# A change to a kernel

A Trainium2 kernel in raw Bass. Each change is traced through the code before it is run; then its result is given, and at the end why.

## The inputs

From the reference program:

~~~python
D_MODEL = 2048
BATCH = 1
SEQ = 256
DEPTH = 1
MIX_WIDTH = D_MODEL
MLA_WIDTH = D_MODEL // 2
HGRN_WIDTH = MIX_WIDTH - MLA_WIDTH
MLA_HEADS = 8
MLA_V_DIM = MLA_WIDTH // MLA_HEADS
MLA_NOPE_DIM = 128
MLA_ROPE_DIM = 64
MLA_Q_RANK = D_MODEL // 4
MLA_KV_RANK = D_MODEL // 8
ROPE_BASE = 10000.0
Q_BLOCK = 128
HGRN_HEADS = 8
HGRN_KEY_DIM = 128
HGRN_VAL_DIM = HGRN_WIDTH // HGRN_HEADS
HGRN_QK_WIDTH = HGRN_HEADS * HGRN_KEY_DIM
HGRN_CHUNK = 64
D_FF = 4 * D_MODEL
NORM_EPS = 1e-6
N_MOD = 6
IN_WIDTH = MLA_Q_RANK + MLA_KV_RANK + MLA_ROPE_DIM + 3 * HGRN_QK_WIDTH + 2 * HGRN_WIDTH
GRID_W = 64
WIN_R = 8
WIN_C = 16
ATTN_HEADS = 8
HEAD_DIM = 128
D_ATTN = ATTN_HEADS * HEAD_DIM
D_CONV = D_MODEL // 2
CONV_WIDTH = 31
CONV_PAD = CONV_WIDTH // 2
D_FF_2 = -(-8 * D_MODEL // (3 * 256)) * 256
EPS = 1e-6
IN_SPLITS = [D_ATTN, D_ATTN, D_ATTN, D_CONV, D_CONV, D_MODEL, D_MODEL]
N_IN = sum(IN_SPLITS)
_drawn_inputs = setup_inputs
def setup_inputs(seed=0):
    out = dict(first_inputs(seed))
    for name, value in second_inputs(seed + 1).items():
        if name != "x":
            out[name + "_2"] = value
    return out
def setup_inputs(seed=0):
    import zlib
    import numpy as np
    out = dict(_drawn_inputs(seed))
    spreads = {}
    factors = {'post_mix_g': 2.77,
     'pre_mlp_g': 2.831,
     'post_mlp_g': 2.819,
     'q_norm_g': 8.0,
     'kv_norm_g': 5.683,
     'hgrn_norm_g': 12.739,
     'hgrn_lb_logits_fwd': 3.093,
     'hgrn_lb_logits_bwd': 3.414,
     'rpb_2': 2.677,
     'conv_ln_b_2': 3.74,
     'b_dw_2': 2.782}
    for name, (base, spread) in spreads.items():
        noise = np.random.default_rng([zlib.crc32(name.encode()), seed]).standard_normal(out[name].shape)
        drawn = base * np.exp(spread * noise) if base else spread * noise
        out[name] = __import__('jax').numpy.asarray(drawn.astype(out[name].dtype))
    for name, factor in factors.items():
        out[name] = (out[name] * factor).astype(out[name].dtype)
    return out
~~~

## The kernel

This version passes the check below. Parts that the changes do not touch are left out, as marked.

~~~python
from contextlib import ExitStack
import numpy as np
import concourse.bass as bass
from concourse import mybir
F32 = mybir.dt.float32
F32R = mybir.dt.float32r
I32 = mybir.dt.int32
U8 = mybir.dt.uint8
ALU = mybir.AluOpType
ACT = mybir.ActivationFunctionType
AX = mybir.AxisListType
P = 128
T = 256
D = 2048
DT = D // P
HEADS = 8
# ... lines 17 to 19 left out
NW = 512
SLOTS = 4
MW = 1024
# ... lines 23 to 25 left out
WIDTH = [2 * P * n for n in PAIRS]
PIECE_ROWS = [4 // n for n in PAIRS]
# ... lines 28 to 37 left out
Q_RANK, KV_RANK, ROPE = 512, 256, 64
# ... lines 39 to 48 left out
ROUND_TAPS = 10, 4, 17
TWO_PI = 2 * np.pi
# ... lines 51 to 55 left out
COLUMN, _at = {}, 0
for _name, _rows in VECTORS:
    COLUMN[_name] = _at
# ... lines 59 to 65 stand in the diff
STRIPS = P // STRIP
def constants():
    c = np.zeros((P, C_COLS), np.float32)
# ... lines 69 to 83 stand in the diff
    masks = np.zeros((P, 2, len(LEVELS), P // 2), np.int32)
    for n, m in enumerate(LEVELS):
        blocks = np.arange(P).reshape(-1, 2, m)
# ... lines 87 to 89 left out
    return c, masks.reshape(P, -1)
# ... lines 91 to 103 left out
        self.w, self.act, self.row_tile, self.row_tiles = w, act, row_tile, row_tiles
        self.col0, self.width, self.tiles, self.out, self.kind = col0, width, tiles, out, kind
        self.step, self.tmp = step, tmp
# ... lines 107 to 109 left out
class Phase:
    def __init__(self, name, iters, body, side=(), outer=False):
        self.name, self.iters, self.body, self.side = name, iters, body, list(side)
        self.chunks = [(b, k0, kn) for b, (lin, _, _) in enumerate(body) for k0, kn in lin.chunks]
        if outer:
            self.chunks.sort(key=lambda c: c[1])
        self.n_chunks = len(self.chunks)
        self.n_panels = len(body)
        self.slot_uses = [sum(j % SLOTS == s for j in range(self.n_chunks)) for s in range(SLOTS)]
def sides(pieces, chunks):
    return [(j, *piece) for j, piece in zip(chunks, pieces, strict=True)]
# ... lines 121 to 143 left out
def build(nc, d, out):
    ctx = ExitStack()
    with ctx:
        at = [-(-nc.sbuf_base // 32) * 32]
        SBUF_END = nc.sbuf_usable_end
        def place(name, shape, dt, offset=None):
            size = int(np.prod(shape[1:])) * {F32: 4, F32R: 4, I32: 4, U8: 1}[dt]
            size = -(-size // 32) * 32
            if offset is None:
                offset = at[0]
                at[0] += size
            assert offset + size <= SBUF_END, (name, offset, size)
            return nc.alloc_sbuf_tensor_at(name, shape, dt, offset=offset)
# ... lines 157 to 164 left out
        x_tok = place("x_tok", [P, 2, D], F32)
        acts_at = at[0]
        acts = place("acts", [P, DT, 2, T], F32R)
# ... lines 168 to 174 stand in the diff
        silu_c = place("silu_c", [P, 2 * DT], F32)
        mods = place("mods", [P, N_MOD * DT], F32)
        gains = place("gains", [P, DT], F32)
        lb = place("lb", [P, 4, HEADS], F32)
        ring = place("ring", [P, 4, T], F32)
# ... lines 180 to 183 left out
        square = ring[:, 0:2, :].rearrange("p k t -> p (k t)")
# ... lines 185 to 193 left out
        size_tile = T * 4
        ps = ctx.enter_context(nc.psum_tensor("ps", [P, 8, 512], F32))
# ... lines 196 to 206 left out
        lat = place("lat", [P, 6, 2, T], F32R, x_at)
# ... lines 208 to 210 left out
        q1 = place("q1", [P, HEADS, 2, T], F32, big)
        att_out = place("att_out", [P, HEADS, 2, T], F32R, big)
        kv1 = place("kv1", [P, HEADS, 2, T], F32, big + 16 * size_tile)
        kf = place("kf", [P, HEADS, T], F32, big + 16 * size_tile)
        kb = place("kb", [P, HEADS, T], F32, big + 24 * size_tile)
        v1_tok = place("v1_tok", [P, 2, HEADS, P], F32, big + 32 * size_tile)
# ... lines 217 to 223 stand in the diff
        ang = place("ang", [P, 3, T], F32, big + 90 * size_tile)
        pos_i = place("pos_i", [P, T], I32, big + 93 * size_tile)
        prob1 = place("prob1", [P, 2, T], F32, big + 88 * size_tile)
        prob1_t = place("prob1_t", [P, 2, 2, T], F32, big + 90 * size_tile)
# ... lines 228 to 233 stand in the diff
        ff_half = D_FF // 2 // P
        ff1 = place("ff1", [P, ff_half, 2, T], F32R, big)
        y_2 = place("y_2", [P, 2, D], F32, big + 2 * ff_half * size_tile)
# ... lines 237 to 241 left out
        heads_2 = place("heads_2", [P, 2, HEADS, T], F32R, big)[:].rearrange("p two h t -> p h two t")
# ... lines 243 to 259 left out
        def lin(*a, **k):
            return Linear(*a, **k)
        in_q = lin(w_in, acts, width=NW, step=NW, kind="tokens_raw", out=q_tok)
        in_kv = lin(w_in, acts, col0=Q_RANK, width=KV_RANK + ROPE, step=NW, kind="tokens_raw", out=kv_tok)
        l_q, l_f, l_b, l_g = (lin(w_in, acts, col0=832 + 1024 * i, out=o)
# ... lines 265 to 272 stand in the diff
        w_or = lin(d["w_out"][0], acts[:, HEADS:], row_tile=HEADS, row_tiles=HEADS, width=NW, step=NW,
                   kind="tokens_add")
        up = [lin(d["w_up"][0], acts, col0=h * D_FF // 2, out=ff1, kind="relu2", tmp=tmp1 if h else tmp_up)
              for h in range(2)]
        down = [lin(d["w_down"][0], ff1, row_tile=h * ff_half, row_tiles=ff_half, width=NW, step=NW,
                    kind="tokens_add" if h else "tokens_part") for h in range(2)]
        in_2 = lin(d["w_in_2"][0], acts, out=pr2)
        in_v = lin(d["w_in_2"][0], acts, col0=2 * HEADS * P, width=NW, step=NW, kind="tokens_raw",
                   out=v2_tok[:].rearrange("p s h d -> p s (h d)"))
        att_o = lin(d["w_attn_o_2"][0], heads_2, row_tiles=8, out=gate2[:, 0:16, :], kind="gated", tmp=tmp2)
        conv_o = lin(d["w_conv_o_2"][0], acts[:, 8:16], row_tiles=8, out=gate2[:, 0:16, :],
                     kind="gated_add", tmp=tmp2)
        out_2 = lin(d["w_out_2"][0], acts, width=NW, step=NW, kind="tokens")
        gate_l = lin(d["w_gate_up_2"][0], acts, out=None, kind="gate", tmp=tmp3)
        up_l = lin(d["w_gate_up_2"][0], acts, col0=ug, out=ff2, kind="up", tmp=tmp3)
        down2 = lin(d["w_down_2"][0], ff2, row_tiles=D_FF2 // P, width=NW, step=NW, kind="tokens")
        gate_a, shift_m, scale_m = ([(s, r, i) for r in range(DT) for i in range(D // MW)] for s in (2, 3, 4))
# ... lines 290 to 296 stand in the diff
            Phase("in_hg", 1, [(l_g, i, 0) for i in range(4)], sides(scale_m[0:6], range(1, 7))),
            Phase("w_oa", 1, [(w_oa, i, 0) for i in range(4)], sides(scale_m[6:22], sorted([*range(4, 16), 5, 6, 8, 9]))),
            Phase("w_or", 1, [(w_or, i, 0) for i in range(4)], sides(scale_m[22:32], range(10))),
            Phase("up_0", 8, [(up[0], 0, 2), (up[0], 1, 2)], sides([(5, r, i) for r in range(2) for i in range(2)], (1, 3, 5, 7))),
            Phase("down_0", 1, [(down[0], i, 0) for i in range(4)]),
            Phase("up_1", 8, [(up[1], 0, 2), (up[1], 1, 2)]),
            Phase("down_1", 1, [(down[1], i, 0) for i in range(4)]),
            Phase("in_c", 4, [(in_2, 12, 2), (in_2, 13, 2)]),
            Phase("in_qk", 4, [(in_2, 0, 2), (in_2, 1, 2)]),
            Phase("in_v2", 1, [(in_v, i, 0) for i in range(2)]),
            Phase("in_g", 1, [(in_2, 20 + i, 0) for i in range(16)]),
            Phase("att_o", 1, [(att_o, i, 0) for i in range(panels)]),
            Phase("conv_o", 1, [(conv_o, i, 0) for i in range(panels)]),
            Phase("out_2", 1, [(out_2, i, 0) for i in range(4)]),
            Phase("gate_up", D_FF2 // CW, [(gate_l, 0, 1), (up_l, 0, 1)]),
            Phase("down_2", 1, [(down2, i, 0) for i in range(D // NW)]),
# ... lines 313 to 334 left out
        def freed(ph, it, j, first):
            if j >= SLOTS:
                return chunk_seq(ph, it, j - SLOTS) + 1
            if first:
                before = ph.last_before[j % SLOTS]
# ... lines 340 to 468 left out
        const_set, cols_turned, cols_moved, x_parked = map(
# ... lines 470 to 472 left out
        c_sig, c_silu = map(sem, ("c_sig", "c_silu"))
        lb_diff, lb_sig, f_sig, lb_done, f_done, k_done, ksum_done, q_done = map(
            sem, ("lb_diff", "lb_sig", "f_sig", "lb_done", "f_done", "k_done", "ksum_done", "q_done"))
        diag_mm, diag_moved = map(sem, ("diag_mm", "diag_moved"))
        ho_stat, ln_stat = Count(sem("ho_stat")), Count(sem("ln_stat"))
        level_mm, level_selected, level_updated, off_mm, off_moved = map(
# ... lines 479 to 486 stand in the diff
            sem, ("bias_landed", "bias_mm", "bias_done", "cb_sig", "z_done", "conv_step"))
        ln_mm, ln_mean, ln_center, ln_sq, ln_norm, ln_sig, gates_sig = map(
            sem, ("ln_mm", "ln_mean", "ln_center", "ln_sq", "ln_norm", "ln_sig",
                  "gates_sig"))
        gate_ready, out_stored = map(sem, ("gate_ready", "out_stored"))
# ... lines 492 to 494 left out
        def _(sp):
            sp.dma_start(consts[:, :], d["consts"]).then_inc(loads, 16)
            for dst, src in vector_loads(d, v_rows, early=True):
                sp.dma_start(dst, src).then_inc(loads, 16)
# ... lines 499 to 514 left out
            def chunk(ph, it, j, first):
# ... lines 516 to 522 left out
                src = lin_.w[row:row + kn * P, bass.ds(panel * lin_.step + lin_.col0, lin_.width)]
                slot = j % SLOTS
                to = wide[0][:, slot, 0:kn, 0:lin_.width] if lin_.by_token else w_raw[:, slot, 0:kn, 0:lin_.width]
                sp.dma_start(to, src.rearrange("(k p) n -> p k n", p=P)).then_inc(landed[slot], 16)
# ... lines 527 to 554 left out
            for g in range(8):
                half, quarter = divmod(g, 4)
                cut = slice(quarter * NW, (quarter + 1) * NW)
                sp.wait_ge(*o_4.added(g + 1))
                sp.dma_start(out[0, half * P:(half + 1) * P, cut], y_4[:, half, cut]).then_inc(out_stored, 16)
            sp.wait_ge(out_stored, 8 * 16)
        @block.gpsimd
        def _(pool):
# ... lines 563 to 570 stand in the diff
                lin_, p0, _ = ph.body[b]
                if j == 0:
                    pool.wait_ge(shift_used, FIRST_CHUNK)
                if j >= SLOTS:
                    pool.wait_ge(lo_ready, j - SLOTS + 1)
                pool.dma_start(wide[0][:, j % SLOTS, 0:kn, 0:lin_.width],
                               lin_.w[k0 * P:(k0 + kn) * P,
                                      p0 * lin_.step + lin_.col0:p0 * lin_.step + lin_.col0 + lin_.width]
# ... lines 579 to 582 left out
            for k in range(DT):
# ... lines 584 to 586 left out
                pool.tensor_scalar(ring[:, k % 4, :], acts[:, k, 0, :].bitcast(F32), tile[:, c0 + k:c0 + k + 1], None,
                                   ALU.subtract).then_inc(t_2.ring.sem, 1)
            pool.wait_ge(summed, summed_all("down_1"))
            pool.wait_ge(*t_3.turned(DT))
            for r in range(GRID_ROWS):
                for i in range(GRID_ROWS):
                    src = bass.AP(d["rpb_2"].tensor,
# ... lines 594 to 598 left out
                    pool.dma_start(bias[rows, r // 2, :, i, :], src).then_inc(bias_landed, 16)
            pool.wait_ge(ln_norm, 2 * HEADS)
            pool.dma_start(row_3[:, :], d["mix_post_g_2"][0:1, :].to_broadcast([P, D])).then_inc(row_3_landed, 16)
            pool.wait_ge(extra, extra_all("gate_up"))
            pool.dma_start(row_4[:, :], d["ffn_post_g_2"][0:1, :].to_broadcast([P, D])).then_inc(row_4_landed, 16)
        @block.tensor
        def _(pe):
# ... lines 606 to 673 left out
            def turn(t, tiles):
                for k in tiles:
# ... lines 676 to 681 left out
                    mm.then_inc(t.turned.sem, 1)
# ... lines 683 to 706 left out
            def attention_step(a, scores, u):
# ... lines 708 to 720 left out
                if 0 <= v < UNITS:
# ... lines 722 to 727 left out
                    mm.then_inc(a.turned.sem, 1)
# ... lines 729 to 733 left out
            def bias_step(i):
                if i >= 4:
                    pe.wait_ge(bias_done, i - 3)
                pe.matmul(ps[:, 4 + i % 4, :], consts[:, C_FLIP:C_FLIP + P], bias_rows[:, i, :],
                          start=True, stop=True).then_inc(bias_mm, 1)
            def beside(ph, j, first):
                if ph.name == "in_v":
# ... lines 741 to 750 stand in the diff
                        pe.wait_ge(*att1.v_moved(4))
                    if 11 <= j < 11 + ATT_STEPS:
                        attention_step(att1, scores_1, j - 11)
# ... lines 754 to 785 left out
            def turn_vectors(tiles):
                for t in tiles:
                    rows = min(P, N_COLUMNS - t * P)
                    pe.transpose(ps[:, 4 + t // 4, (t % 4) * P:(t % 4) * P + rows], v_rows[0:rows, t, :],
                                 consts[0:rows, C_IDENT:C_IDENT + rows]).then_inc(cols_turned, 1)
# ... lines 791 to 832 left out
            def turn_x(half):
                for quarter in range(4):
# ... lines 835 to 841 left out
                    mm.then_inc(t_1.turned.sem, 2)
            def opening_chunk(block, c):
# ... lines 844 to 847 left out
                if j < 3:
                    pe.wait_ge(cols_moved, V_TILES)
# ... lines 850 to 876 left out
                    opening_chunk(BLOCKS - 2, c)
                for c in range(BLOCK_CHUNKS[BLOCKS - 1]):
                    opening_chunk(BLOCKS - 1, c)
# ... lines 880 to 905 stand in the diff
                pe.wait_ge(ksum_done, 1)
                for h in range(HEADS):
                    for half in range(2):
                        i = 2 * h + half
                        cut = slice(half * P, (half + 1) * P)
# ... lines 911 to 928 left out
            def level_step(step):
# ... lines 930 to 934 left out
                for i in range(2 * HEADS):
                    h, half = divmod(i, 2)
                    q_ = qq[:, h, half * P:(half + 1) * P].rearrange("p (b two m) -> p b two m", two=2, m=m)
# ... lines 938 to 1026 left out
        def _(act):
            def round_chunk(ph, it, j, first):
# ... lines 1029 to 1038 left out
                if lin_.by_token:
                    act.copy(wide[1][:, slot, 0:kn, 0:lin_.width],
                             wide[0][:, slot, 0:kn, 0:lin_.width]).then_inc(hi_ready, 1)
                else:
                    act.copy(w_hi[:, slot, 0:kn, 0:lin_.width],
                             w_raw[:, slot, 0:kn, 0:lin_.width]).then_inc(hi_ready, 1)
# ... lines 1045 to 1049 left out
            def evict(ph, it, b, first):
# ... lines 1051 to 1059 left out
                act.copy(half_sum[:, pair, 0:n, :], ps[:, 2 * pair:2 * pair + n, T:2 * T]).then_inc(half_ready, 1)
# ... lines 1061 to 1065 left out
            def token_squares(ph, b):
# ... lines 1067 to 1069 left out
                if kind in ("tokens_raw", "tokens_part"):
# ... lines 1071 to 1074 left out
                    act.copy(o, ps[:, bank:bank + 2, 0:lin_.width]).then_inc(summed, 1)
# ... lines 1076 to 1084 left out
                for half in range(2):
                    if b or half:
                        act.wait_ge(*o.squared(2 * b + half))
                    if kind == "tokens":
                        if half == 1:
                            act.wait_ge(*o.weighed(b + 1))
                        src = ps[:, 2 * bank_pair(ph, b) + half, :]
                    else:
                        src = o.y[:, half, b * NW:(b + 1) * NW]
# ... lines 1094 to 1120 left out
            def latent_squares(b):
                tok, rank = ((q_tok, Q_RANK), (kv_tok, KV_RANK))[b]
                for half in range(2):
                    if b or half:
                        act.wait_ge(lat_squared, 2 * b + half)
                    act.activation(square[:, 0:rank], tok[:, half, 0:rank], ACT.Square,
                                   accum_out=lat_root[:, b, half:half + 1]).then_inc(lat_squared, 1)
            def latent_norm():
                act.wait_ge(lat_stat, 2)
                act.activation(lat_root[:, :, :], lat_root[:, :, :], ACT.Sqrt).then_inc(lat_stat, 1)
            def latent_scale():
                act.wait_ge(lat_stat, 4)
                for b, (tok, rank) in enumerate(((q_tok, Q_RANK), (kv_tok, KV_RANK))):
                    for half in range(2):
                        act.activation(tok[:, half, 0:rank], tok[:, half, 0:rank], ACT.Identity,
                                       scale=lat_root[:, b, half:half + 1]).then_inc(lat_scaled, 1)
            def latent_high():
                act.wait_ge(lat_turned, 1)
# ... lines 1139 to 1145 stand in the diff
                for i in range(4):
                    act.wait_ge(*o.row_mm(1))
                    act.copy(o.row[:, i * NW:(i + 1) * NW], ps[:, 4 + i, :]).then_inc(o.row_moved.sem, 1)
            def pieces():
                for i in range(8):
                    quarter, half = divmod(i, 2)
                    yield i, half, slice(quarter * NW, (quarter + 1) * NW)
# ... lines 1153 to 1163 left out
            def square_last(o, ph, half):
# ... lines 1165 to 1168 left out
                if o.partial:
# ... lines 1170 to 1173 left out
                    src = o.y[:, half, b * NW:(b + 1) * NW]
                else:
# ... lines 1176 to 1179 left out
                    src = ps[:, 2 * bank_pair(ph, b) + half, :]
# ... lines 1181 to 1188 left out
            def turn_high(t, tiles):
                for k in tiles:
                    src = ps[:, 4 + k // 2 % 4, k % 2 * T:(k % 2 + 1) * T]
                    act.wait_ge(*t.turned((k | 1) + 1))
# ... lines 1193 to 1205 left out
            def split_tiles(s, first, end):
                for k in range(first, end, 2):
                    act.copy(s.dst[:, k:k + 2, 0, :], s.src[:, k:k + 2, :]).then_inc(s.hi.sem, 1)
            def move_values(tok, turned, moved):
                flat = tok.rearrange("p s h d -> p (s h d)")
                for i in range(4):
                    act.wait_ge(*turned(4 * i + 4))
                    act.copy(flat[:, i * 512:(i + 1) * 512], ps[:, 4 + i, :]).then_inc(moved.sem, 1)
            def attention_step(a, u):
                if u < UNITS:
                    act.wait_ge(*a.maxed(2 * u + 2))
                    if u >= 2:
                        act.wait_ge(*a.turned(u - 1))
                    src = ps[:, 4 + u % 2, 0:T] if a.bias is None else a.prob[:, u % 2, :]
# ... lines 1220 to 1222 left out
                if 2 <= u < UNITS + 2:
                    v = u - 2
                    h, half = divmod(v, 2)
                    act.wait_ge(*a.turned(v + 1))
# ... lines 1227 to 1230 left out
                if u >= 4 and u % 2 == 0 and (u - 4) // 2 < HEADS:
                    h = (u - 4) // 2
                    act.wait_ge(*a.out(h + 1))
                    act.copy(a.dst[:, h, 0, :], ps[:, 7, 0:T]).then_inc(a.hi.sem, 1)
            def beside(ph, it, j, first):
# ... lines 1236 to 1261 left out
                if ph.name == "att_o":
                    if 2 <= j <= 5:
                        for k in (2 * j - 4, 2 * j - 3):
# ... lines 1265 to 1267 left out
                            act.activation(ring[:, k % 4, :], zc[:, k, :], ACT.Square).then_inc(ln_sq, 1)
# ... lines 1269 to 1291 left out
            def start():
# ... lines 1293 to 1297 left out
                move_vectors(range(1, V_TILES))
                for half in range(2):
                    for quarter in range(4):
                        act.wait_ge(*t_1.turned(8 * half + 2 * quarter + 2))
                        act.copy(x_turned[:, 4 * quarter:4 * quarter + 4, half * P:(half + 1) * P],
                                 ps[:, quarter, :].rearrange("p (i t) -> p i t", i=4)).then_inc(x_parked, 1)
                act.wait_ge(x_parked, 8)
                for block in range(BLOCKS):
# ... lines 1306 to 1310 left out
                        act.activation(acts[:, k, 0, :], x_turned[:, k, :], ACT.Identity, scale=gains[:, k:k + 1],
                                       bias=mods[:, k:k + 1]).then_inc(t_1.hi.sem, 1)
                    for c in range(KEPT, BLOCK_CHUNKS[block]):
# ... lines 1314 to 1320 stand in the diff
                    act.wait_ge(opening_mm, block)
                act.copy(scale_rows[:, 0:WIDTH[block]], ps[:, 6, 0:WIDTH[block]]).then_inc(row_out, 1)
            def after_opening():
# ... lines 1324 to 1343 left out
            def hgrn_step(g):
                if g == 4:
                    flat = a_diag[:].rearrange("p h s t -> p (h s t)")
                    act.wait_ge(diag_mm, 16)
                    for i in range(4):
                        act.copy(flat[:, i * 512:(i + 1) * 512], ps[:, 4 + i, :]).then_inc(diag_moved, 1)
                if g == 22:
                    flat = a_off[:].rearrange("p s h t -> p (s h t)")
                    for i in range(4):
                        act.wait_ge(off_mm, 4 * i + 4)
                        act.copy(flat[:, i * 512:(i + 1) * 512], ps[:, 4 + i, :]).then_inc(off_moved, 1)
                    act.wait_ge(summed, summed_all("in_hg"))
                    act.activation(hb[:, :, :], hg[:, :, :], ACT.Sigmoid).then_inc(hg_sig, 1)
                if g == 24:
                    flat = qb[:].rearrange("p h t -> p (h t)")
                    squared = kf[:].rearrange("p h t -> p (h t)")
                    for i in range(4):
                        cut = slice(i * 512, (i + 1) * 512)
                        act.wait_ge(ho_mm, 2 * i + 2)
                        act.copy(flat[:, cut], ps[:, 4 + i, :]).then_inc(ho_moved, 1)
# ... lines 1364 to 1367 left out
                if g == 29:
                    for i in range(2):
                        heads = slice(4 * i, 4 * i + 4)
                        act.wait_ge(h_out, 2 * i + 2)
                        act.copy(acts[:, HEADS + 4 * i:HEADS + 4 * i + 4, 0, :], qb[:, heads, :]).then_inc(h_hi, 1)
# ... lines 1373 to 1418 left out
        def _(dve):
            count = [0]
            def link(ins):
                ins.then_inc(dve_chain, 1)
                count[0] += 1
                dve.wait_ge(dve_chain, count[0])
            def remainder(ph, it, j):
# ... lines 1426 to 1428 left out
                cut = (slice(None), slot, slice(0, kn), slice(0, lin_.width))
# ... lines 1430 to 1436 left out
            def beside(ph, it, j, first):
                for piece in pieces_at(ph, j):
                    modulation(ph, it, first, *piece)
                if ph.name == "in_v":
# ... lines 1441 to 1447 stand in the diff
                    if j == 36:
                        take_mods(2, 4, 5)
# ... lines 1450 to 1470 left out
                if ph.name in ("in_qk", "in_v2", "in_g"):
                    round_ = ("in_qk", "in_v2", "in_g").index(ph.name)
                    taps, before = ROUND_TAPS[round_], sum(ROUND_TAPS[:round_])
# ... lines 1474 to 1478 left out
            def modulation(ph, it, first, n, section, r, i):
# ... lines 1480 to 1486 left out
                else:
                    dve.wait_ge(side_products, piece_seq(ph, it, n) - 1)
                    ins = dve.scalar_tensor_tensor(acc, mod_w[:, slot, :], c, acc, ALU.mult, ALU.add)
                ins.then_inc(side_products, 1)
            def convolution(tile, n, done):
# ... lines 1492 to 1500 left out
                else:
                    dve.wait_ge(conv_step, done)
                    ins = dve.scalar_tensor_tensor(o, z_, w, o, ALU.mult, ALU.add)
# ... lines 1504 to 1628 left out
            def add_last(o, ph, half):
                b = ph.n_panels - 1
                if o.partial:
# ... lines 1632 to 1636 left out
                    ins = dve.tensor_tensor(y, y, ps[:, 2 * bank_pair(ph, b) + half, :], ALU.add)
                    ins.then_inc(*((summed, 1) if half else (o.half_added.sem, 1)))
            def weigh_last(o, ph, half):
# ... lines 1640 to 1647 left out
                else:
                    ins = dve.tensor_tensor(y, ps[:, 2 * bank_pair(ph, b) + half, :], row, ALU.mult)
# ... lines 1650 to 1660 left out
            def turn_low(o, t, before, ph):
                for k in range(DT + 2):
# ... lines 1663 to 1667 left out
                    if k >= 2:
                        n = k - 2
                        src = ps[:, 4 + n // 2 % 4, n % 2 * T:(n % 2 + 1) * T]
                        if t.shift is not None:
                            dve.wait_ge(*t.ring(n + 1))
# ... lines 1673 to 1676 left out
                        ins = dve.scalar_tensor_tensor(acts[:, n, 1, :], src, t.gain[:, n:n + 1], less,
# ... lines 1678 to 1724 left out
            def latent_norm():
                dve.wait_ge(lat_squared, 4)
                for b, rank in enumerate((Q_RANK, KV_RANK)):
                    dve.tensor_scalar(lat_root[:, b, :], lat_root[:, b, :], 1.0 / rank, EPS, ALU.mult,
# ... lines 1729 to 1734 stand in the diff
                    dve.wait_ge(lat_hi, rounded)
                    dve.scalar_tensor_tensor(lat[:, k, 1, :], ps[:, k % 4, k // 4 * T:(k // 4 + 1) * T], latent_gain(k),
                                             lat[:, k, 0, :].bitcast(F32), ALU.mult,
                                             ALU.subtract).then_inc(lat_lo, 1)
# ... lines 1739 to 1745 left out
            def split_tiles(s, first, end):
                for k in range(first, end, 2):
                    dve.wait_ge(*s.hi(k // 2 + 1))
                    dve.tensor_tensor(s.dst[:, k:k + 2, 1, :], s.src[:, k:k + 2, :],
                                      s.dst[:, k:k + 2, 0, :].bitcast(F32), ALU.subtract).then_inc(s.lo.sem, 1)
            def attention_step(a, u):
                if u < UNITS:
                    dve.wait_ge(*a.scores(u + 1))
                    src = ps[:, 4 + u % 2, 0:T]
                    if a.bias is not None:
                        if u >= 2:
                            dve.wait_ge(*a.turned(u - 1))
# ... lines 1758 to 1763 left out
                        src = a.prob[:, u % 2, :]
                    dve.tensor_reduce(small[:, u, 0:1], src, AX.X, ALU.max).then_inc(a.maxed.sem, 1)
# ... lines 1766 to 1816 left out
            def take_mods(groups, before, bank=4):
                dve.wait_ge(mod_mm, before + groups)
# ... lines 1819 to 1821 left out
                dve.wait_ge(mods_done, before + groups)
# ... lines 1823 to 1855 left out
            def shift_piece(block, p):
                n = FIRST_PIECE[block] + p
                width, rows = WIDTH[block], PIECE_ROWS[block]
# ... lines 1859 to 1863 left out
                for k in range(rows):
# ... lines 1865 to 1868 left out
                    else:
                        dve.wait_ge(shift_used, SHIFT_OPS[n] + k)
                        ins = dve.scalar_tensor_tensor(acc, w, c, acc, ALU.mult, ALU.add)
# ... lines 1872 to 1892 left out
            def apply_block(block):
# ... lines 1894 to 1899 left out
                for k in tiles:
                    dve.tensor_scalar(ring[:, k % 4, :], x_turned[:, k, :], gains[:, k:k + 1], mods[:, k:k + 1],
                                      ALU.mult, ALU.add).then_inc(t_1.ring.sem, 1)
                for k in tiles:
                    dve.wait_ge(*t_1.ring(k + 1))
# ... lines 1905 to 1927 left out
            def hgrn_step(g):
# ... lines 1929 to 1945 left out
                if g == 29:
                    dve.wait_ge(hg_gate, 1)
                    for i in range(2):
                        heads, banks = slice(4 * i, 4 * i + 4), slice(4 + 2 * i, 6 + 2 * i)
# ... lines 1950 to 1963 left out
            def level_step(step):
# ... lines 1965 to 1968 left out
                dve.wait_ge(level_mm, step + 1)
                if step:
                    dve.wait_ge(level_selected, step)
                a = a_diag[:].rearrange("p h s (b two m) -> p (h s) b two m", two=2, m=m)
                got = ps[:, 4 + 2 * way:6 + 2 * way, :].rearrange("p k (g b m) -> p (k g) b m", g=8, m=m)
                mask = masks[:, way, n, :].rearrange("p (g b m) -> p g b m", g=1, m=m)
                dve.copy_predicated(a[:, :, :, late, :], mask.to_broadcast([P, 2 * HEADS, 64 // m, m]),
                                    got).then_inc(level_selected, 1)
                q_ = qq[:].rearrange("p h (b two m) -> p (h b) two m", two=2, m=m)
                k_ = kk[:].rearrange("p h (b two m) -> p (h b) two m", two=2, m=m)
                f_ = ff[:].rearrange("p h (b two m) -> p (h b) two m", two=2, m=m)
                pairs = HEADS * T // (2 * m)
                dve.tensor_tensor(q_[:, :, late, :], q_[:, :, late, :],
                                  f_[:, :, early, 0:1].to_broadcast([P, pairs, m]),
                                  ALU.mult).then_inc(level_updated, 1)
                dve.tensor_tensor(k_[:, :, early, :], k_[:, :, early, :],
                                  f_[:, :, late, 0:1].to_broadcast([P, pairs, m]),
                                  ALU.mult).then_inc(level_updated, 1)
                dve.wait_ge(level_updated, 3 * step + 2)
# ... lines 1988 to 2006 stand in the diff
                for c in (c1, c2, c3):
                    link(dve.scalar_tensor_tensor(a, n, -c, a, ALU.mult, ALU.add))
                link(dve.tensor_scalar(a, a, quarter * TWO_PI, 3.1415925, ALU.add, ALU.min))
# ... lines 2010 to 2028 stand in the diff
                half = slice(4 * i, 4 * i + 4)
                dve.wait_ge(cb_sig, i + 1)
# ... lines 2031 to 2050 left out
def follow_stream(eng, phases, split, evict, hooks, beside, opening=None, boundary=None, boundaries=()):
    def run(ph, it, first, before, after):
        for b in range(len(ph.body)):
            ids = chunk_ids(ph, b)
            turned = first and b == 0 and ph.name in boundaries
# ... lines 2056 to 2079 left out
    before = None
    for ph, after in zip(phases, [*phases[1:], None]):
# ... lines 2082 to 2086 left out
        before = (ph, ph.iters - 1, last, ph.iters == 1)
def chunk_ids(ph, b):
    return [j for j, (bb, _, _) in enumerate(ph.chunks) if bb == b]
def vector_loads(d, v_rows, early):
    for name, rows in VECTORS:
        src = d[name].rearrange("a (r p) -> (a r) p", p=P) if name != "w_dw_2" else \
            d[name][0].rearrange("j (r p) -> (j r) p", p=P)
        done = 0
        while done < rows:
            tile, at_row = divmod(COLUMN[name] + done, P)
            n = min(rows - done, P - at_row)
            if early == (tile == 0):
                yield v_rows[at_row:at_row + n, tile, :], src[done:done + n, :]
# ... lines 2100 to 2104 left out
INPUTS = ["x", "positions", "w_mod", "w_in", "w_uq", "w_ukv", "w_out", "w_up", "w_down", "w_in_2",
          "rpb_2", "w_attn_o_2", "w_conv_o_2", "w_out_2", "w_gate_up_2", "w_down_2"]
ROWS = ["mix_post_g_2", "ffn_post_g_2"]
def kernel(**inputs):
    import concourse.bacc as bacc
    from concourse.bass_utils import run_bass_kernel_spmd
    nc = bacc.Bacc("TRN2", target_bir_lowering=False, num_devices=1)
    arrays, d = {}, {}
# ... lines 2113 to 2118 stand in the diff
    build(nc, d, out)
    r = run_bass_kernel_spmd(nc, [arrays], core_ids=[0])
    return r.results[0]["out"]
~~~

## The check

Each version is built for the chip and then run in the instruction-level simulator with its race detector on. The run must end, and the outputs must be finite and agree with the reference within bounds. A version can fail by a data race, a semaphore race, a deadlock, NaN or inf, wrong values, a read of memory that it has not written, or a refusal by the build. The simulator fills memory that was never written with NaN and refuses most reads of bytes that still belong to an earlier tile.

## Change 1, to the kernel above

~~~diff
--- before.py
+++ after.py
@@ -59,7 +59,7 @@
     _at += _rows
 N_COLUMNS = _at
 V_TILES = -(-N_COLUMNS // P)
-C_IDENT, C_FLIP, C_RT, C_WIN, C_FREQ, C_HEAD = 0, 128, 256, 320, 384, 385
+C_IDENT, C_FLIP, C_RT, C_WIN, C_FREQ, C_HEAD = 0, 128, 256, 384, 448, 449
 C_STRIPS = C_HEAD + 2 * HEADS
 C_COLS = C_STRIPS + 1
 STRIP = 32
@@ -69,15 +69,16 @@
     c[:, C_IDENT:C_IDENT + P] = np.eye(P)
     c[:, C_FLIP:C_FLIP + P] = np.kron(np.eye(2), np.eye(GRID_W)[::-1])
     half = ROPE // 2
-    for i in range(half):
-        c[ROPE + half + i, C_RT + i] = -1.0
-        c[ROPE + i, C_RT + half + i] = 1.0
+    for first in (0, ROPE):
+        for i in range(half):
+            c[first + half + i, C_RT + first + i] = -1.0
+            c[first + i, C_RT + first + half + i] = 1.0
     w = np.arange(GRID_W)
     start = np.clip(w - WIN_C // 2, 0, GRID_W - WIN_C)
     outside = (w[None] < start[:, None]) | (w[None] >= start[:, None] + WIN_C)
     c[:, C_WIN:C_WIN + GRID_W] = np.where(np.tile(outside, (2, 1)), -1e30, 0.0)
     freq = np.float32(10000.0) ** (-np.arange(half, dtype=np.float32) / np.float32(half))
-    c[ROPE:, C_FREQ] = np.tile(freq, 2)
+    c[:, C_FREQ] = np.tile(freq, 4)
     c[:, C_HEAD + HEADS] = 1.0
     c[::STRIP, C_STRIPS] = 1.0
     s = np.arange(P)[:, None]
@@ -168,7 +169,7 @@
         big = at[0]
         at[0] += BIG_BYTES
         half_sum = place("half_sum", [P, 2, 2, T], F32)
-        cols = place("cols", [P, V_TILES * P], F32)
+        cols = place("cols", [P, N_COLUMNS], F32)
         consts = place("consts", [P, C_COLS], F32)
         masks = place("masks", [P, 2, len(LEVELS), P // 2], U8)
         ones = place("ones", [P, P], F32)
@@ -217,7 +218,7 @@
         qb = place("qb", [P, HEADS, T], F32, big + 32 * size_tile)
         hb = place("hb", [P, HEADS, T], F32, big + 40 * size_tile)
         q_tok = place("q_tok", [P, 2, Q_RANK], F32, big + 40 * size_tile)
-        kv_tok = place("kv_tok", [P, 2, KV_RANK + ROPE], F32, big + 44 * size_tile)
+        kv_tok = place("kv_tok", [P, 2, KV_RANK + 2 * ROPE], F32, big + 44 * size_tile)
         hq = place("hq", [P, HEADS, T], F32, big + 48 * size_tile)
         hv_tok = place("hv_tok", [P, 2, HEADS, P], F32, big + 56 * size_tile)
         cos_sin = place("cos_sin", [P, 2, T], F32, big + 88 * size_tile)
@@ -228,6 +229,9 @@
         rot = place("rot", [P, 2, T], F32, big + 94 * size_tile)
         hg = place("hg", [P, HEADS, T], F32, big + 88 * size_tile)
         kr = ring[:, 2, :]
+        kr_apart = ring[:, 0:2, :]
+        q1_plain = q1[:, :, 0, :]
+        q1_turned = q1[:].rearrange("p (i two) s t -> p i two s t", two=2)[:, :, 1, 1, :]
         y_1 = place("y_1", [P, 2, D], F32, acts_at)
         xh_1 = place("xh_1", [P, 2, D], F32, big)
         row_1 = place("row_1", [P, D], F32, big + 16 * size_tile)
@@ -265,8 +269,8 @@
                               for i, o in ((0, hq), (1, hf), (2, hb), (4, hg)))
         l_v = lin(w_in, acts, col0=832 + 3 * 1024, width=NW, step=NW, kind="tokens_raw",
                   out=hv_tok[:].rearrange("p s h d -> p s (h d)"))
-        uq = lin(d["w_uq"][0], lat, row_tiles=4, width=192, step=192, tiles=(0, ROPE),
-                 out=q1[:].rearrange("p h two t -> p (h two) t"))
+        uq = lin(d["w_uq"][0], lat, row_tiles=4, out=q1_plain)
+        uq_r = lin(d["w_uq"][0], lat, row_tiles=4, col0=HEADS * P, out=q1_turned)
         ukv = lin(d["w_ukv"][0], lat[:, 4:6], row_tiles=2,
                   out=kv1[:].rearrange("p h two t -> p (h two) t"))
         w_oa = lin(d["w_out"][0], att_out, row_tiles=HEADS, width=NW, step=NW, kind="tokens_part")
@@ -290,7 +294,7 @@
         phases = plan([
             Phase("in_s", 1, [(in_q, 0, 0), (in_kv, 0, 0), (l_v, 0, 0)], outer=True),
             Phase("in_v", 1, [(l_v, 1, 0)], sides(gate_a[0:9], (0, 0, 1, 1, *range(2, 7)))),
-            Phase("uq", 1, [(uq, i, 0) for i in range(HEADS)], sides(gate_a[9:15], range(1, 7))),
+            Phase("uq", 1, [*((uq, i, 0) for i in range(4)), *((uq_r, i, 0) for i in range(2))], sides(gate_a[9:15], range(6))),
             Phase("ukv", 1, [(ukv, i, 0) for i in range(HEADS)]),
             Phase("in_f", 1, [(x, i, 0) for x in (l_f, l_b, l_q) for i in range(4)],
                   sides(gate_a[15:32] + shift_m, sorted([*range(4), *range(9, 48), 33, 35, 36, 40, 41, 43]))),
@@ -479,8 +483,8 @@
             sem, ("level_mm", "level_selected", "level_updated", "off_mm", "off_moved"))
         ho_mm, ho_moved, ho_sq, ho_sum, hg_sig, hg_gate, h_out, h_hi, h_lo = map(
             sem, ("ho_mm", "ho_moved", "ho_sq", "ho_sum", "hg_sig", "hg_gate", "h_out", "h_hi", "h_lo"))
-        lat_squared, lat_stat, lat_scaled, lat_turned, lat_hi, lat_lo, kr_moved = map(
-            sem, ("lat_squared", "lat_stat", "lat_scaled", "lat_turned", "lat_hi", "lat_lo", "kr_moved"))
+        lat_squared, lat_stat, lat_scaled, lat_turned, lat_hi, lat_lo, kr_moved, kr_doubled = map(
+            sem, ("lat_squared", "lat_stat", "lat_scaled", "lat_turned", "lat_hi", "lat_lo", "kr_moved", "kr_doubled"))
         pos_landed, angles, sines, rot_mm, rot_done = map(
             sem, ("pos_landed", "angles", "sines", "rot_mm", "rot_done"))
         bias_landed, bias_mm, bias_done, cb_sig, z_done, conv_step = map(
@@ -563,8 +567,7 @@
             pool.dma_start(masks_i[:, :], d["masks"]).then_inc(late_loads, 16)
             for dst, src in vector_loads(d, v_rows, early=False):
                 pool.dma_start(dst, src).then_inc(late_loads, 16)
-            pool.dma_start(pos_i[ROPE:P, :],
-                           d["positions"][0:1, :].to_broadcast([ROPE, T])).then_inc(pos_landed, 16)
+            pool.dma_start(pos_i[:, :], d["positions"][0:1, :].to_broadcast([P, T])).then_inc(pos_landed, 16)
             ph = phases[0]
             for j in range(ph.n_chunks):
                 b, k0, kn = ph.chunks[j]
@@ -741,10 +744,10 @@
                     if j == 4:
                         turn_latent()
                 if ph.name == "in_f":
-                    if j < 5:
+                    if j < 3:
                         rotate(j)
                     if j == 9:
-                        pe.wait_ge(rot_done, 15)
+                        pe.wait_ge(rot_done, 10)
                         pe.wait_ge(summed, summed_all("ukv"))
                         turn_values(att1.v, att1.v_turned)
                     if j == 11:
@@ -880,26 +883,25 @@
             def turn_latent():
                 pe.wait_ge(summed, 3)
                 pe.wait_ge(lat_scaled, 4)
+                pe.wait_ge(kr_doubled, 1)
                 for k in range(7):
                     for half in range(2):
                         src = q_tok[:, half, k * P:(k + 1) * P] if k < 4 else \
-                            kv_tok[:, half, (0, P, P + ROPE)[k - 4]:(P, 2 * P, 2 * P + ROPE)[k - 4]]
+                            kv_tok[:, half, (k - 4) * P:(k - 3) * P]
                         mm = pe.transpose(ps[:, k % 4, k // 4 * T + half * P:k // 4 * T + (half + 1) * P], src, ident)
                 mm.then_inc(lat_turned, 1)
             def rotate(i):
                 if i == 0:
                     pe.wait_ge(kr_moved, 1)
                     pe.wait_ge(lat_lo, 6)
-                if i == 4:
-                    pe.wait_ge(rot_done, 3)
                 pe.wait_ge(summed, summed_all("uq"))
-                rhs = kr[ROPE:P, :] if i == 0 else q1[ROPE:P, 2 * i - 2:2 * i, 1, :]
-                pe.matmul(ps[ROPE:P, 4 + i % 4, 0:T if i == 0 else 2 * T], consts[ROPE:P, C_RT:C_RT + ROPE], rhs,
+                rhs = kr if i == 0 else q1_turned[:, 2 * i - 2:2 * i, :]
+                pe.matmul(ps[:, 4 + i, 0:T if i == 0 else 2 * T], consts[:, C_RT:C_RT + P], rhs,
                           start=True, stop=True).then_inc(rot_mm, 1)
             def scores_1(h, half, o):
                 q_ = slice(half * P, (half + 1) * P)
                 pe.matmul(o, q1[:, h, 0, q_], kv1[:, h, 0, :], start=True, stop=False)
-                return pe.matmul(o, q1[ROPE:P, h, 1, q_], kr[ROPE:P, :], start=False, stop=True)
+                return pe.matmul(o, q1_turned[:, h // 2, q_], kr_apart[:, h % 2, :], start=False, stop=True)
             def diagonal():
                 pe.wait_ge(summed, summed_all("in_f"))
                 pe.wait_ge(mods_done, 8)
@@ -1139,7 +1141,7 @@
                 for k in LATENT_ORDER:
                     src = ps[:, k % 4, k // 4 * T:(k // 4 + 1) * T]
                     if k == 6:
-                        act.copy(kr[ROPE:P, :], src[ROPE:P]).then_inc(kr_moved, 1)
+                        act.copy(kr, src).then_inc(kr_moved, 1)
                     else:
                         act.activation(lat[:, k, 0, :], src, ACT.Identity, scale=latent_gain(k)).then_inc(lat_hi, 1)
             def keep_row(o):
@@ -1314,7 +1316,7 @@
                         round_chunk(phases[0], 0, 3 * FIRST_PAIR[block] + c, True)
                     if block == 0:
                         act.wait_ge(angles, 2)
-                        act.activation(cos_sin[ROPE:P, :, :], ang[ROPE:P, 0:2, :], ACT.Sin).then_inc(sines, 1)
+                        act.activation(cos_sin[:, :, :], ang[:, 0:2, :], ACT.Sin).then_inc(sines, 1)
             def scale_row(block):
                 act.wait_ge(scale_used, FIRST_PIECE[block] + PIECES[block])
                 if block:
@@ -1441,7 +1443,7 @@
                     if j == 7:
                         latent_low()
                 if ph.name == "in_f":
-                    if 4 <= j < 9:
+                    if 4 <= j < 7:
                         rope(j - 4)
                     if 14 <= j < 14 + ATT_STEPS:
                         attention_step(att1, j - 14)
@@ -1729,6 +1731,7 @@
                                       ALU.add).then_inc(lat_stat, 1)
                 dve.wait_ge(lat_stat, 3)
                 dve.reciprocal(lat_root[:, :, :], lat_root[:, :, :]).then_inc(lat_stat, 1)
+                dve.tensor_copy(kv_tok[:, :, KV_RANK + ROPE:], kv_tok[:, :, KV_RANK:KV_RANK + ROPE]).then_inc(kr_doubled, 1)
             def latent_low():
                 dve.wait_ge(kr_moved, 1)
                 for k, rounded in LATENT_ROUNDED.items():
@@ -1988,19 +1991,18 @@
                 dve.tensor_tensor(f_[:, :, 0, 0:1], f_[:, :, 0, 0:1], f_[:, :, 1, 0:1],
                                   ALU.mult).then_inc(level_updated, 1)
             def rope_angles(part):
-                r = slice(ROPE, P)
                 c1 = 6.28125
                 c2 = float(np.float32(np.floor((TWO_PI - c1) * 2 ** 21) / 2 ** 21))
                 c3 = TWO_PI - c1 - c2
                 magic = 12582912.0
                 if part == 0:
                     dve.wait_ge(pos_landed, 16)
-                    link(dve.tensor_copy(ang[r, 1, :], pos_i[r, :]))
-                    link(dve.tensor_scalar(ang[r, 1, :], ang[r, 1, :], consts[r, C_FREQ:C_FREQ + 1], None, ALU.mult))
-                    link(dve.tensor_copy(ang[r, 0, :], ang[r, 1, :]))
+                    link(dve.tensor_copy(ang[:, 1, :], pos_i[:, :]))
+                    link(dve.tensor_scalar(ang[:, 1, :], ang[:, 1, :], consts[:, C_FREQ:C_FREQ + 1], None, ALU.mult))
+                    link(dve.tensor_copy(ang[:, 0, :], ang[:, 1, :]))
                     return
                 i, quarter = part - 1, (0.25, 0.0)[part - 1]
-                a, n = ang[r, i, :], ang[r, 2, :]
+                a, n = ang[:, i, :], ang[:, 2, :]
                 link(dve.tensor_scalar(n, a, 1 / TWO_PI, quarter, ALU.mult, ALU.add))
                 link(dve.tensor_scalar(n, n, magic, None, ALU.add))
                 link(dve.tensor_scalar(n, n, -magic, None, ALU.add))
@@ -2010,19 +2012,25 @@
                 dve.tensor_scalar(a, a, -3.1415925, None, ALU.max).then_inc(angles, 1)
                 dve.wait_ge(angles, i + 1)
             def rope(i):
-                r = slice(ROPE, P)
                 n = 1 if i == 0 else 2
-                x = ring[r, 2:3, :] if i == 0 else q1[r, 2 * i - 2:2 * i, 1, :]
+                x = ring[:, 2:3, :] if i == 0 else q1_turned[:, 2 * i - 2:2 * i, :]
+                before = 3 * i + (i > 0)
                 if i == 0:
                     dve.wait_ge(sines, 1)
                 dve.wait_ge(rot_mm, i + 1)
-                turned = ps[r, 4 + i % 4, 0:n * T].rearrange("p (h t) -> p h t", t=T)
-                sin, cos = (cos_sin[r, k:k + 1, :].to_broadcast([ROPE, n, T]) for k in (1, 0))
-                dve.tensor_tensor(rot[r, 0:n, :], turned, sin, ALU.mult).then_inc(rot_done, 1)
+                turned = ps[:, 4 + i, 0:n * T].rearrange("p (h t) -> p h t", t=T)
+                sin, cos = (cos_sin[:, k:k + 1, :].to_broadcast([P, n, T]) for k in (1, 0))
+                dve.tensor_tensor(rot[:, 0:n, :], turned, sin, ALU.mult).then_inc(rot_done, 1)
                 dve.tensor_tensor(x, x, cos, ALU.mult).then_inc(rot_done, 1)
-                dve.wait_ge(rot_done, 3 * i + 2)
-                dve.tensor_tensor(x, x, rot[r, 0:n, :], ALU.add).then_inc(rot_done, 1)
-                dve.wait_ge(rot_done, 3 * i + 3)
+                dve.wait_ge(rot_done, before + 2)
+                if i == 0:
+                    for n in range(2):
+                        r, other = slice(n * ROPE, (n + 1) * ROPE), slice((1 - n) * ROPE, (2 - n) * ROPE)
+                        dve.memset(kr_apart[other, n, :], 0.0)
+                        dve.tensor_tensor(kr_apart[r, n, :], kr[r, :], rot[r, 0, :], ALU.add).then_inc(rot_done, 1)
+                    return
+                dve.tensor_tensor(x, x, rot[:, 0:n, :], ALU.add).then_inc(rot_done, 1)
+                dve.wait_ge(rot_done, before + 3)
             def gate_z():
                 gate_half(0)
             def gate_half(i):
@@ -2113,6 +2121,8 @@
     for name in INPUTS + ROWS + [n for n, _ in VECTORS]:
         arrays[f"in_{name}"] = np.ascontiguousarray(inputs[name])
     arrays["in_consts"], arrays["in_masks"] = constants()
+    heads = arrays["in_w_uq"].reshape(1, Q_RANK, HEADS, P + ROPE)
+    arrays["in_w_uq"] = np.concatenate([heads[..., :P].reshape(1, Q_RANK, -1), heads[..., P:].reshape(1, Q_RANK, -1)], 2)
     for key, a in arrays.items():
         d[key[3:]] = nc.dram_tensor(key, a.shape, mybir.dt.from_np(a.dtype), kind="ExternalInput").ap()
     out = nc.dram_tensor("out", (1, T, D), F32, kind="ExternalOutput").ap()
~~~

### Trace

1. Hunks in order.
- C_RT becomes 128 columns wide (256..383); C_WIN moves to 384, C_FREQ to 448, C_HEAD to 449.
- The rotation matrix gets two 64-row blocks, and the frequencies fill all 128 partitions.
- `cols` shrinks to N_COLUMNS; `kv_tok` rows grow from 320 to 384.
- New views: `kr_apart` (ring 0 and 1), `q1_plain`, `q1_turned`.
- `uq` is split into four plain panels and two rotary panels; its side pieces sit on chunks 0..5.
- `kr_doubled` is a new semaphore.
- The position DMA, cosine/sine, angles and `kr` use all partitions.
- `rotate` and `rope` run for 3 values of i, and PE waits for `rot_done` 10.
- `scores_1` contracts 128 partitions; the host regroups `w_uq`.

2. Constants. The matrix has C_RT+128 = 384 = C_WIN, C_WIN+64 = 448 = C_FREQ, then C_HEAD 449. C_COLS = 449+16+1 = 466. Columns 0..63 use rows 0..63 and columns 64..127 use rows 64..127, so each head in a pair turns alone. `np.tile(freq, 4)` has 128 values. `consts` grows from a padded 1632 to 1888 bytes. N_COLUMNS and the lines of `move_vectors` are left out, so the exact `cols` saving and its copy width cannot be formed. `turn_vectors` produces exactly `min(P, N_COLUMNS - t * P)` columns for the last tile.

3. Does `kv_tok` now hit `hq`? It starts at big+44 units of 1024 bytes and holds 2*384*4 = 3072 bytes, ending at 47. `hq` starts at 48. `hb` (40..48) already overlapped and is used later. The line that slices the token output is left out.

4. The doubled columns. DVE waits for `lat_squared` 4, which ACT posts after the kv copy, then copies columns 256..319 into 320..383 and increments `kr_doubled`. ACT's `latent_scale` writes only 0:rank, at most 256 in `kv_tok`, so the bytes are disjoint. PE waits for `kr_doubled` 1 before the transposes. k = 6 reads 256:384, all written. Its output is bank 2, columns 256..511, and `act.copy(kr, src)` fills ring 2 on 128 partitions.

5. The host regrouping puts 8*128 = 1024 plain columns first, then 8*64 = 512. `uq` reads 256 columns per panel for four panels. `uq_r` starts at 1024 and covers 512 in two. Tiles 2i and 2i+1 land in `q1_plain`; four rotary tiles land in `q1[:, 2i+1, 1, :]`. Tile i holds heads 2i and 2i+1, in partitions 0..63 and 64..127.

6. Stream counts. `in_f` has 12 panels and side positions up to 47, so a 16-row-tile panel has 4 chunks; `uq` with 4 row tiles has one chunk per panel, hence 6. Slot uses become 2, 2, 1, 1. `slot_uses` counts them by `j % SLOTS == s`, and `freed` reads `ph.last_before[j % SLOTS]`. The six side pieces match range(6) under `strict=True`. Left-out hooks on `uq` cannot be judged.

7. Does an attention result overwrite a rotary query still needed? `att_out` shares the bytes of `q1`. Head 2i writes `att_out[:, 2i, 0/1, :]`; the shared rotary tile is at head 2i+1, part 1. Only head 2i+1's result replaces it, and `act.wait_ge(*a.out(h + 1))` puts the main part after that head's PE work. The odd placement keeps head 2i from destroying it. The even part-1 slots are never written, but no printed reader touches them.

8. Rotation on PE. Trip 0 waits for `kr_moved` and writes bank 4, 256 columns. Trips 1 and 2 read tiles 0:2 and 2:4 and write 512 columns in banks 5 and 6. No bank is reused, so the removed `rot_done` 3 wait has no subject. `summed_all("uq")` precedes every query read.

9. DVE counts. `rope(0)` increments to 1 and 2, waits for 2, then its two additions reach 4. `rope(1)`: before = 4, increments 5 and 6, wait 6, addition 7, wait 7. `rope(2)`: before = 7, then 8, 9, wait 9, addition 10. PE's wait at j = 9 is met exactly. The inner loop reuses the name `n`, but every use of the earlier value is behind it and the function returns.

10. Ring 0 and 1. `square` was written there by ACT; DVE already waited for `lat_squared` 4. For n = 0, rows 64..127 are zeroed and rows 0..63 get `kr` plus `rot`; for n = 1 the reverse. Both addition inputs start at the same partition, 0 or 64. Head h takes variant `h % 2`, so the neighbour's 64 query rows meet finite zeros. Does the memset without an increment reach PE safely? PE waits for 10, posted by later instructions of the same strictly FIFO queue. The Trainium skill's page "TensorE: Matmul & The Clock Gate" states that VectorE is strict FIFO. `rope(1)` and `rope(2)` with their waits also stand between.

11. One wait is gone: `rope(0)` returns without waiting for 4, and `rope(1)` overwrites `rot` while the two additions read it. At j = 5 no side piece runs, since `in_f` positions skip 4..8, and `rot_mm` 2 does not depend on these additions. Only queue order separates them. This is write-after-read on one engine: the earlier instruction consumes its elements ahead of the later one in the same pipe. The measured hazard of the Trainium skill's page "VectorE: DVE Perf Modes" is read-after-write. `level_step` does wait in a comparable case (`3 * step + 2`), so a strict detector could object; this stays a risk.

12. Full-partition angles. `ang` 90..93, `pos_i` 93..94, `rot` 94..96 and `cos_sin` 88..90 do not overlap. `prob1` and `prob1_t` overlay them only after PE's wait for 10. `q1_turned` reads by DVE follow `rot_mm` i+1, which follows `summed_all("uq")`.

13. Weighing. The layout, counts and score products agree. The riskiest new access is the rewrite of `rot` in `rope(1)`, ordered after `rope(0)` only by DVE's queue; the riskiest cross-engine read, `kr_apart` on PE, is closed by `pe.wait_ge(rot_done, 10)`. If the first is counted as a hazard, a data race is the likely failure. The forecast is narrowly a pass.

Verdict before the run: it passes the check (chance of passing: 60 in 100).

### Result

The version failed with a data race.

~~~text
RaceCondition: Single-core race (core 0)
WRITE(rot_106) without proper synchronization with prior op READ(rot_106) which is DVE instruction #252, but this WRITE is only synchronized with DVE instructions through #250.
Prior Instruction I-15989 : DVE TensorTensor out=[dt.float32@ring_63_set:[[1024, 64], [1, 256]]] in=[dt.float32@ring_63_set+512:[[1024, 64], [1, 256]], dt.float32@rot_106_set:[[512, 64], [1, 256]]] op=AluOpType.add  update:S[rot_done]++1
Current Instruction I-15995 : DVE TensorTensor wait:S[rot_mm]>=2 out=[dt.float32@rot_106_set:[[512, 128], [1, 512]]] in=[dt.float32@ps_set+2560:[[4096, 128], [1, 512]], dt.float32@cos_sin_101_set+256:[[512, 128], [0, 2], [1, 256]]] op=AluOpType.mult  update:S[rot_done]++1
~~~

## Trying a fix

Step 11 named this as a risk. The READ of `rot` (#252) is the first `kr_apart` addition; the WRITE is `rope(1)`'s first multiply, after `rot_done` 2 (#250). One wait for 4, after the loop, must cover both additions.

~~~diff
--- before.py
+++ after.py
@@ -2029,4 +2029,5 @@
                         dve.memset(kr_apart[other, n, :], 0.0)
                         dve.tensor_tensor(kr_apart[r, n, :], kr[r, :], rot[r, 0, :], ALU.add).then_inc(rot_done, 1)
+                    dve.wait_ge(rot_done, before + 4)
                     return
                 dve.tensor_tensor(x, x, rot[:, 0:n, :], ALU.add).then_inc(rot_done, 1)
~~~

With `before` 0 the wait asks for 4, which the two additions ahead of it supply, so it cannot deadlock, and `rope(1)` then overwrites `rot` after both reads. Later counts, PE's 10 included, stay. The memsets precede counted additions in DVE's queue. The remaining risk is a later fault hidden by this one, such as a left-out writer of ring 0 or 1 during attention. Chance of passing: 82 in 100.

The patched version passed the check.

The run confirms that with one wait for `rot_done` 4 the changed kernel passes the check, which finds no second fault behind the race; the patched version was not run on a chip. The patch cures the fault: the write of `rot` is now ordered after both additions. The rest of the change stays.

## Why change 1 failed

The deciding rule comes from the message: in this check a write after a read needs a wait that covers the read, or an explicit drain between the two, even when both are on DVE. Before the change, `dve.wait_ge(rot_done, 3 * i + 3)` closed every trip of `rope` and protected `rot`.

For the chip, the Trainium skill's page "VectorE: DVE Perf Modes" gives a model of held Vector instructions. The n = 1 addition reads SBUF from quadrant 2 after one that read from quadrant 0, so it is held until the first addition finishes. The first later instruction whose SBUF read starts in quadrant 0 is held too; that is the `rope(1)` multiply, which reads `cos_sin`, at the latest. By that model only the checker objects; this is not run, and no vendor document describes the model.

The trace in hindsight. Step 11 found the exact pair and then excused it: "the earlier instruction consumes its elements ahead of the later one in the same pipe". That was assumed, and the absence of a measured write-after-read hazard was taken as safety. The printed code argued against relying on it. The new tail keeps `dve.wait_ge(rot_done, before + 3)` only for i = 1 and 2, and `rot_mm` 2 carries nothing about the additions. `level_step` also waits for `3 * step + 2`. Step 13 should therefore have made the data race the forecast.

For the check, step 10 holds on the uncounted memsets: the message counts DVE instructions as synchronized "through #250", so a wait on a later DVE increment covers the earlier ones, and the patched version passes with the memsets still uncounted. The counts of 4, 7 and 10 in step 9 are right.

To carry over. When one trip of a loop gains an early `return`, list the waits below it that the trip now skips, and check which scratch buffer the next trip rewrites; this check wants a semaphore wait or an explicit drain for a write after a read even between two DVE instructions.
